# A change to a kernel

A Trainium2 kernel in raw Bass. Each change is traced through the code before it is run; then its result is given, and at the end why.

## The inputs

From the reference program:

~~~python
D_MODEL = 1024
BATCH = 1
SEQ = 512
DEPTH = 1
MEM_LEN = 256
CONV_CH = D_MODEL
CONV_K = 31
DIFF_HEADS = D_MODEL // 128
DIFF_HEAD_DIM = 64
DIFF_V_DIM = 2 * DIFF_HEAD_DIM
DIFF_WIDTH = DIFF_HEADS * DIFF_V_DIM
X_HEADS = 4
X_HEAD_DIM = D_MODEL // X_HEADS
X_WIDTH = X_HEADS * X_HEAD_DIM
N_BRANCH = 3
Q_BLOCK = 128
IN_SIZES = (
    2 * CONV_CH,
    CONV_CH,
    DIFF_WIDTH,
    DIFF_WIDTH,
    DIFF_WIDTH,
    DIFF_WIDTH,
    X_WIDTH,
    X_WIDTH,
    N_BRANCH * D_MODEL,
)
IN_COLS = sum(IN_SIZES)
IN_SPLITS = tuple(int(c) for c in np.cumsum(IN_SIZES)[:-1])
MIX_A = D_MODEL // 2
MIX_B = D_MODEL - MIX_A
CHUNK = 128
A_GROUPS = 4
A_GROUP_DIM = MIX_A // A_GROUPS
B_HEAD_DIM = 64
B_HEADS = MIX_B // B_HEAD_DIM
LORA_W = 64
LORA_A = 64
LORA_G = 160
RWKV_COLS = 3 * MIX_B + LORA_W + LORA_A + LORA_G
IN_COLS_2 = 2 * MIX_A + RWKV_COLS
FFN_HIDDEN = ((8 * D_MODEL + 3 * 256 - 1) // (3 * 256)) * 256
ALPHA = (2 * DEPTH) ** 0.25
LN_EPS = 1e-5
def setup_inputs(seed=0):
    out = dict(first_inputs(seed))
    for name, value in second_inputs(seed + 1).items():
        if name != "x":
            out[name + "_2"] = value
    return out
def setup_inputs(seed=0):
    import zlib
    import numpy as np
    out = dict(_drawn_inputs(seed))
    spreads = {}
    factors = {'mem_norm_g': 8.0,
     'conv_dw_b': 7.106,
     'conv_ln_g': 5.176,
     'conv_ln_b': 31.511,
     'diff_qn_g': 4.538,
     'diff_kn_g': 4.833,
     'lambda_q1': 3.237,
     'lambda_q2': 200.0,
     'diff_subln_g': 4.407,
     'x_qn_g': 8.0,
     'x_kn_g': 8.0,
     'emb_ln_b_2': 2.793,
     'b_ada_2': 4.839,
     'sg_ln_g_2': 29.589,
     'sg_ln_b_2': 64.0,
     'b_s_2': 7.138,
     'w_up_2': 8.0,
     'a0_2': 8.0,
     'a_up_2': 3.065,
     'k_k_2': 182.474,
     'k_a_2': 8.0,
     'r_k_2': 3.428,
     'lnx_g_2': 28.423,
     'lnx_b_2': 64.0,
     'ln1_b_2': 2.82,
     'ln2_b_2': 2.905}
    for name, (base, spread) in spreads.items():
        noise = np.random.default_rng([zlib.crc32(name.encode()), seed]).standard_normal(out[name].shape)
        drawn = base * np.exp(spread * noise) if base else spread * noise
        out[name] = __import__('jax').numpy.asarray(drawn.astype(out[name].dtype))
    for name, factor in factors.items():
        out[name] = (out[name] * factor).astype(out[name].dtype)
    return out
~~~

## The kernel

This version passes the check below. Parts that the changes do not touch are left out, as marked.

~~~python
import itertools
import math
import numpy as np
import concourse.bass as bass
from concourse import mybir
FP32 = mybir.dt.float32
FP32R = mybir.dt.float32r
ACT = mybir.ActivationFunctionType
ALU = mybir.AluOpType
AX = mybir.AxisListType.X
P = 128
D = 1024
S = 512
M = 256
KT = D // P
# ... lines 16 to 35 left out
RAW, SPLIT = 4, 3
# ... lines 37 to 48 left out
ROW_SPOT = {"emb": "even", "ln1": "odd", "ln2": "even", "sg": "sg"}
# ... lines 50 to 75 left out
        for pair in range(KT // 2):
# ... lines 77 to 91 left out
        for half, pair in KEY_PAIRS.get(n, ()):
# ... lines 93 to 147 left out
    def up(self, *key):
        self.count += self.step
        if self.counting:
            assert key not in self.value, key
            self.value[key] = self.count
        assert self.value[key] == self.count, key
        return self.sem, self.step
    def at(self, *key):
        return self.sem, self.value.get(key, 1) if self.counting else self.value[key]
# ... lines 157 to 161 left out
    def up(self):
        self.count += 1
        return self.sem, 1
# ... lines 165 to 196 left out
        self.nc, self.at, self.end = nc, at, end
# ... lines 198 to 214 left out
def build(nc, dram, out):
# ... lines 216 to 227 left out
    def signal(name, step=1):
        signals.append(Signal(nc.alloc_semaphore(name), step))
        return signals[-1]
# ... lines 231 to 247 left out
    fold = usable("fold", [P, 4, KT])
# ... lines 249 to 291 left out
    bias = [here(f"bias{n}", [P, S]) for n in range(2)]
# ... lines 293 to 420 left out
        at = COLUMN_AT[name] + n
# ... lines 422 to 438 left out
    def key_turned_bank(h, c):
        return key_places["xk turned", h][:, cut(c, M)]
# ... lines 441 to 448 left out
    def spread(ap, n):
        return ap.rearrange("p (o c) -> p o c", o=1).broadcast_to([P, n, ap.shape[1]])
    def corner(part):
        return cut(part, CHUNK), cut(part, CHUNK)
    consts = signal("consts_ready")
    pool_own = chain("pool_own")
    act_own = chain("act_own")
    dve_own = chain("dve_own")
    columns_loaded = signal("columns_loaded", 16)
    raw_loaded = [signal(f"raw{n}_loaded", 16) for n in range(RAW)]
    weight_hi, weight_lo, ada_done = signal("weight_hi"), signal("weight_lo"), signal("ada_done")
    weight_lo_pool = signal("weight_lo_pool")
    product = signal("product")
    taken = {"act": signal("taken_act"), "dve": signal("taken_dve")}
    x_loaded = [signal(f"x{t}_loaded", 16) for t in range(TT)]
    mem_loaded = [signal(f"mem{t}_loaded", 16) for t in range(MT)]
    again_loaded = [signal(f"x_again{t}_loaded", 16) for t in range(TT)]
# ... lines 466 to 472 stand in the diff
    turned, turned_hi, turned_lo = signal("turned"), signal("turned_hi"), signal("turned_lo")
    conv_tapped, conv_done = signal("conv_tapped"), signal("conv_done")
    conv_mean, conv_centred = signal("conv_mean"), signal("conv_centred")
    conv_parts, conv_parts_out = signal("conv_parts"), signal("conv_parts_out")
    conv_sq, conv_summed, conv_r = signal("conv_sq"), signal("conv_summed"), signal("conv_r")
    conv_normed, conv_silu, conv_gated = signal("conv_normed"), signal("conv_silu"), signal("conv_gated")
    branch_hi, branch_lo = signal("branch_hi"), signal("branch_lo")
    y_added, y_hi, y_lo = signal("y_added"), signal("y_hi"), signal("y_lo")
    norm_sq, norm_sum, norm_r = signal("norm_sq"), signal("norm_sum"), signal("norm_r")
    squares_added = signal("squares_added")
    norm_hi, norm_lo = signal("norm_hi"), signal("norm_lo")
    key_rooted, key_rows, key_turned = signal("key_rooted"), signal("key_rows"), signal("key_turned")
    v_hi, v_lo = signal("v_hi"), signal("v_lo")
    score, top, tops_ready = signal("score"), signal("top"), signal("tops_ready")
    expd, mixed = signal("expd"), signal("mixed")
    p_turned, p_hi, p_lo = signal("p_turned"), signal("p_hi"), signal("p_lo")
    value, o_sq, o_sum = signal("o_value"), signal("o_sq"), signal("o_sum")
# ... lines 490 to 511 left out
    def start_pass():
        progress.update(hi=0, lo=0, gains=0)
# ... lines 514 to 518 left out
    def activate(act, o, i, func, bias=0.0, scale=1.0, accum=None):
        if func in (ACT.Exp, ACT.Ln) and table[0] != LN_EXP:
            act.preload_act_table_set(LN_EXP)
            table[0] = LN_EXP
        elif func not in (ACT.Exp, ACT.Ln, ACT.Copy, ACT.Square, ACT.Identity):
            table[0] = func
        if accum is None:
            return act.activation(o, i, func, bias=bias, scale=scale)
        return act.activation(o, i, func, bias=bias, scale=scale, accum_out=accum)
# ... lines 528 to 539 left out
    def feed_hi(act, count=1):
        for _ in range(count):
            n = progress["hi"]
            if n == len(fed):
                return
            progress["hi"] += 1
# ... lines 546 to 558 left out
        return weight_lo_pool.at(u) if u in by_pool else weight_lo.at(u)
    def split_lo(engine, u, ready):
        hi, lo = weight_parts(u)
        engine.wait_ge(*weight_hi.at(u))
        engine.tensor_tensor(lo[:, :], raw[u % RAW][:, :], view(hi[:, :]), ALU.subtract).then_inc(*ready.up(u))
    def feed_lo(dve, count=1):
        for _ in range(count):
            while progress["lo"] < len(plan):
                u = progress["lo"]
                progress["lo"] += 1
                if u in by_half:
                    continue
                slot = raw[u % RAW][:, :]
                if plan[u][2] == "A":
# ... lines 573 to 578 left out
                    continue
# ... lines 580 to 591 left out
    def sync_program(sp):
# ... lines 593 to 609 left out
        for t in range(TT):
            sp.wait_ge(*row_ready.at("ln2", t, 1))
            sp.dma_start(out[cut(t), :], x_rows[t][:, :]).then_inc(*stored.up(t))
        sp.wait_ge(*stored.at(TT - 1))
    def pool_program(pool):
# ... lines 615 to 646 left out
        for h in range(HEADS):
            if h >= 2:
                pool.wait_ge(*top.at("d", h - 2, TT - 1, 1))
            pool.tensor_scalar(bias[h % 2][:, :], distance[:, :], 2.0 ** (-8.0 * (h + 1) / HEADS), None,
# ... lines 651 to 663 left out
        for half in range(2):
            pool.dma_start(rows[half][:, :], dram["emb_ln_g"][:, cut(half, 512)].broadcast_to([P, 512])).then_inc(
                *rows_loaded.up("emb", half, 0))
            pool.dma_start(rows[2 + half][:, :], dram["emb_ln_b"][:, cut(half, 512)].broadcast_to([P, 512])).then_inc(
                *rows_loaded.up("emb", half, 1))
# ... lines 669 to 691 left out
        for n in range(1, 6):
            pool.tensor_tensor(wide_levels[:, n, :], wide_levels[:, n, :], ident[:, :], ALU.add).then_inc(*levels_ready.up(n))
# ... lines 694 to 706 left out
        pool.wait_ge(*moved.at("emb", TT - 1, 1))
# ... lines 708 to 716 left out
        norm_rows("ln1")
        pool.wait_ge(*moved.at("ln1", TT - 1, 1))
        norm_rows("ln2")
    def feature_unit(pe, label, bank, rhs, width=S, mid=None, ready=None, mid_at=KT // 2):
        u = index[label]
        hi, lo = parts[turn_of[u] % SPLIT]
        pe.wait_ge(*lo_ready(u))
        for k in range(KT):
            if ready:
                pe.wait_ge(*ready(k))
            done = mm3(pe, bank[:, 0:width], (hi[:, cut(k)], lo[:, cut(k)]), (rhs[0][:, k, 0:width], rhs[1][:, k, 0:width]),
# ... lines 728 to 731 left out
    def first_units(pe, what, labels, rhs):
        use = [(unit_bank(pe, label), weight_parts(index[label])) for label in labels]
        for label in labels:
            pe.wait_ge(*lo_ready(index[label]))
        def products(g, features):
            tokens = turned_columns(g)
            for k in features:
                pe.wait_ge(*turned_lo.at(what, g, k))
                for label, (bank, (hi, lo)) in zip(labels, use):
                    done = mm3(pe, bank[:, tokens], (hi[:, cut(k)], lo[:, cut(k)]), (rhs[0][:, k, tokens], rhs[1][:, k, tokens]),
# ... lines 742 to 751 left out
    def token_steps(pe, label, pair, out_banks, lhs, bank_of):
        u = index[(*label, pair)]
        hi, lo = parts[turn_of[u] % SPLIT]
        tiles, last = TILES[label[0]], pair == KT // 2 - 1
        pe.wait_ge(*lo_ready(u))
        for t in range(tiles):
            if pair == 0:
                out_banks.append(bank_of(t))
            for j in range(2):
                k = 2 * pair + j
                done = mm3(pe, out_banks[t], (lhs[0][:, k, cut(t)], lhs[1][:, k, cut(t)]),
                           (hi[:, cut(j, 512)], lo[:, cut(j, 512)]), k == 0, k == KT - 1)
# ... lines 764 to 768 left out
    def token_rows(pe, label, out_banks, lhs, turn):
        last = KT // 2 - 1
        for t in range(TT):
            for pair in range(1, last + 1):
                if t == 0:
                    pe.wait_ge(*lo_ready(index[(*label, pair)]))
                hi, lo = parts[turn_of[index[(*label, pair)]] % SPLIT]
                for j in range(2):
                    k = 2 * pair + j
                    done = mm3(pe, out_banks[t], (lhs[0][:, k, cut(t)], lhs[1][:, k, cut(t)]),
                               (hi[:, cut(j, 512)], lo[:, cut(j, 512)]), False, k == KT - 1)
# ... lines 780 to 789 left out
    def turned_last(what, k):
        return k if what in ("x", "mem") else k | 1
    def turned_bank(what, g, k):
        return turn_places(what)[what, g, turned_last(what, k)][:, cut(k % 2, M)]
    def turned_columns(g):
        return cut(g, M)
    def pe_turn_pair(pe, what, tiles, g, pair):
        for k in (2 * pair, 2 * pair + 1):
            if k == 2 * pair or turned_last(what, k - 1) != k:
                last = turned_last(what, k)
                turn_places(what).take(pe, (what, g, last), turned_lo, what, g, last)
            for n in range(2):
                if k == 0:
                    pe.wait_ge(*row_ready.at(what, 2 * g + n))
                done = pe.transpose(turned_bank(what, g, k)[:, cut(n)], tiles[2 * g + n][:, cut(k)], ident[:, :])
            done.then_inc(*turned.up(what, g, k))
    def pe_turn_group(pe, what, tiles, g):
        for pair in range(KT // 2):
            pe_turn_pair(pe, what, tiles, g, pair)
    def pe_first_unit(pe, label):
        bank, (hi, lo) = unit_bank(pe, label), parts[turn_of[index[label]]]
        def products(g, k):
            tokens = turned_columns(g)
            pe.wait_ge(*turned_lo.at("x", g, k))
            return mm3(pe, bank[:, tokens], (hi[:, cut(k)], lo[:, cut(k)]), (h_T[0][:, k, tokens], h_T[1][:, k, tokens]),
                       k == 0, k == KT - 1)
        for pair in range(KT // 2):
# ... lines 817 to 853 left out
        bank = square_places.take(pe, "conv_sq", conv_r) if g == 0 else square_places["conv_sq"]
# ... lines 855 to 857 left out
    def pe_key_turn(pe, half):
        for t in range(MT):
            pe.wait_ge(*key_rows.at(half, t))
        for h in (2 * half, 2 * half + 1):
            key_places.take(pe, ("xk turned", h), norm_lo, "xk", h, 1)
# ... lines 863 to 877 left out
        for half, pair in KEY_PAIRS.get(n, ()):
# ... lines 879 to 899 left out
        bank = side.take(pe, ("xs", h, t), expd, "x", h, t)
# ... lines 901 to 907 left out
        bank = side.take(pe, ("xt", h, t), p_lo, "x", h, t)
# ... lines 909 to 913 left out
        bank = side.take(pe, ("xo", h, c), o_gated, "x", h, c)
# ... lines 915 to 987 left out
        bank = side.take(pe, ("dt", h, t), p_lo, "d", h, t)
# ... lines 989 to 993 left out
        bank = side.take(pe, ("do", h), o_normed, h)
# ... lines 995 to 1002 left out
        bank = stats.take(pe, ("do", h), o_r, h)
# ... lines 1004 to 1006 left out
        bank = stats.take(pe, (what, h), norm_r, what, h)
# ... lines 1008 to 1071 left out
    def pe_first_out(pe):
# ... lines 1073 to 1079 left out
        token_rows(pe, ("w_out", 1), out_banks, h_T, lambda: pe_turn_group(pe, "emb", x_rows, 0))
    def pe_second_in(pe):
        first_units(pe, "emb", EARLY[0:2], h2_T)
# ... lines 1083 to 1085 left out
        for pair in range(KT // 2):
# ... lines 1087 to 1108 left out
        bank = feature_banks(f).take(pe, ("w", f), act_f, f, "log_w")
        pe.matmul(bank, lora_w[0:HALF, cols], lora_in[0:HALF, :], start=True, stop=True).then_inc(*pe_f.up(f, "w"))
        bank = feature_banks(f).take(pe, ("a", f), act_f, f, "a")
        pe.matmul(bank, lora_w[HALF:P, cols], lora_in[HALF:P, :], start=True, stop=True).then_inc(*pe_f.up(f, "a"))
        yield
        bank = stats.take(pe, ("kk", f), dve_f, f, "clamped")
# ... lines 1115 to 1123 left out
        bank = stats.take(pe, ("bonus", f), dve_f, f, "bonus")
# ... lines 1125 to 1138 left out
        return pe.matmul(bank[lanes, cut(m, CHUNK)], lhs(m, rows), rhs(m, rows), start=True, stop=True)
    def pe_squares(pe, bank, lhs, rhs, crossed=False, turned=False):
        for m in range(8):
            for part in range(2):
                done = pe_square(pe, bank, lhs, rhs, m, cut(part ^ crossed, CHUNK), cut(part ^ turned, CHUNK))
# ... lines 1144 to 1162 left out
    def pe_chunks(pe, f):
# ... lines 1164 to 1179 left out
        for level in range(6):
# ... lines 1181 to 1187 left out
            pe_squares(pe, bank, masked(0, 0), table(X) if level else identity, turned=level > 1).then_inc(
# ... lines 1189 to 1192 left out
            if level == 0:
                yield
                continue
            if level < 5:
# ... lines 1197 to 1203 left out
                continue
# ... lines 1205 to 1213 left out
        pair = [wide.take(pe, ("GH", f, half), (act_c, dve_c)[half], f, "GH", half) for half in range(2)]
# ... lines 1215 to 1225 left out
        pair = [wide.take(pe, ("QP", f, part), dve_c, f, "Q", part) for part in range(2)]
# ... lines 1227 to 1236 left out
        pair = [wide.take(pe, ("ZY", f, part), act_c, f, "y0", part) for part in range(2)]
# ... lines 1238 to 1272 left out
        bank = state_banks(f).take(pe, ("later", f), dve_s, f, "later")
# ... lines 1274 to 1281 left out
        bank = state_banks(f).take(pe, ("mean", f), dve_s, f, "centred")
# ... lines 1283 to 1285 left out
        bank = state_banks(f).take(pe, ("var", f), act_s, f, "r")
# ... lines 1287 to 1289 left out
        bank = state_banks(f).take(pe, ("gate", f), dve_s, f, "y")
# ... lines 1291 to 1298 left out
    def head_features(features, tokens):
        return itertools.chain(features(0), features(1), tokens(0), tokens(1))
# ... lines 1301 to 1303 left out
    def rwkv_rounds(features, tokens, chunks, states, out_steps, gate_rows):
        interleave(chunks(0), chunks(1), itertools.chain(features(2), features(3)))
# ... lines 1306 to 1323 left out
        for pair in range(KT // 2 - 1):
# ... lines 1325 to 1328 left out
    def pe_second_out(pe):
# ... lines 1330 to 1334 left out
        token_rows(pe, ("w_out_2", 1), out_banks, (Mix(0), Mix(1)), lambda: pe_turn_group(pe, "ln1", x_rows, 0))
    def half_of(n, part):
        return half_slots[half_turn[n, part] % len(half_slots)]
    def pe_whole(pe, n):
        for label in ("ffn_g", "ffn_u"):
            bank = whole_places[label].take(pe, n, *((gate_taken, n) if label == "ffn_g" else (hidden_done, n)))
            for half in range(2):
                part = label[-1] + str(half)
                hi, lo = half_of(n, part)
                pe.wait_ge(*part_lo.at(n, part))
                for j in range(KT // 2):
                    k = half * (KT // 2) + j
                    done = mm3(pe, bank, (hi[:, cut(j)], lo[:, cut(j)]), (h3_T[0][:, k, :], h3_T[1][:, k, :]), k == 0, k == KT - 1)
                done.then_inc(*used.up(n, part))
    def pe_sevens(pe, n):
# ... lines 1350 to 1355 left out
        def product_of(part, bank, start=True):
            hi, lo = half_of(n, part)
# ... lines 1358 to 1360 left out
            for k in range(KT // 2):
                done = mm3(pe, bank[:, 0:M], (hi[:, cut(k)], lo[:, cut(k)]), moving(part, k), start and k == 0,
# ... lines 1363 to 1375 left out
    def pe_ffn(pe):
        first_units(pe, "ln1", EARLY[2:4], h3_T)
# ... lines 1378 to 1385 left out
        def last_product(t, half, n):
            hi, lo = parts[turn_of[index["ffn_out", n]] % SPLIT]
            return mm3(pe, out_banks[t, half], (hidden_hi_of[n][:, cut(t)], hidden_rest[n][:, cut(t)]),
                       (hi[:, cut(half, 512)], lo[:, cut(half, 512)]), False, n == FT - 1)
        for n in range(FT - SPLIT):
            u = index["ffn_out", n]
            hi, lo = parts[turn_of[u] % SPLIT]
            pe.wait_ge(*lo_ready(u))
            pe.wait_ge(*hidden_lo.at(n))
            for t in range(TT):
                for half in range(2):
                    if n == 0:
                        out_banks[t, half] = last_places.take(pe, ("ffn", t, half), row_ready, "x3", t, half)
                    done = mm3(pe, out_banks[t, half], (hidden_hi_of[n][:, cut(t)], hidden_rest[n][:, cut(t)]),
                               (hi[:, cut(half, 512)], lo[:, cut(half, 512)]), n == 0, False)
# ... lines 1401 to 1413 left out
    def act_root(act, o, i, log, scale, bias, got):
        activate(act, log, i, ACT.Ln, bias=bias, scale=scale).then_inc(*act_own.up())
        act.wait_ge(*act_own.last())
        activate(act, o, log, ACT.Exp, scale=-0.5).then_inc(*got)
    def act_square_rows(act, what, t, source, loaded):
        act.wait_ge(*loaded.at())
        activate(act, junk[:, :], source[:, :], ACT.Square, accum=spot(what, "sq", t)).then_inc(*act_own.up())
# ... lines 1421 to 1424 left out
    def act_turned(act, what, hi, gain, g, k):
        act.wait_ge(*turned.at(what, g, turned_last(what, k)))
        activate(act, hi[:, k, turned_columns(g)], turned_bank(what, g, k), ACT.Copy, scale=column(gain, k)).then_inc(
            *turned_hi.up(what, g, k))
    def act_take(act, label, o, func):
        act.wait_ge(*product.at(*label))
        activate(act, o, units[label], func).then_inc(*taken["act"].up(*label))
    def act_norm_root(act, what, h, bank, o, size, width=S):
# ... lines 1433 to 1437 left out
    def act_program(act):
# ... lines 1439 to 1450 left out
        for n in range(KT - 1):
# ... lines 1452 to 1468 left out
            if n == 0:
# ... lines 1470 to 1472 left out
                activate(act, silu_row[:, :], silu_row[:, :], ACT.Silu).then_inc(*silu_row_ready.up())
# ... lines 1474 to 1486 left out
    def act_key_squares(act, half):
        for t in range(MT):
            o = norm_ring.take(act, ("xk", half, t), key_turned, 2 * half + 1)
            act.wait_ge(*product.at("xk", half, "tile", t))
            for m in range(2):
                activate(act, o[:, cut(m, X_DIM)], key_places["xk", half, t][:, cut(m, X_DIM)], ACT.Square,
# ... lines 1493 to 1497 left out
    def act_key_hi(act, half):
        for h in (2 * half, 2 * half + 1):
            act.wait_ge(*key_turned.at(h))
            for c in range(2):
                activate(act, k_x[0][:, 2 * h + c, :], key_turned_bank(h, c), ACT.Copy, scale=column("x_kn_g", c)).then_inc(
# ... lines 1503 to 1506 left out
    def act_keys(act):
# ... lines 1508 to 1515 left out
        def silu(n):
            o = silu_ring.take(act, n, branch_lo, "conv", n)
            act.wait_ge(*conv_normed.at(n))
            activate(act, o, conv[:, n, :], ACT.Silu, bias=column("conv_ln_b", n), scale=column("conv_ln_g", n)).then_inc(
# ... lines 1520 to 1571 left out
    def act_cross(act):
        def exps(h, t):
            o = p_ring.take(act, ("x", h, t), p_turned, "x", h, t)
            act.wait_ge(*top.at("x", h, t))
            activate(act, o[:, 0:M], side["xs", h, t][:, 0:M], ACT.Exp, bias=spot("x", h % 2, t, "top"),
# ... lines 1577 to 1646 left out
    def act_differential(act):
        def exps(h, t):
            n = (t + 1) * P
            act.wait_ge(*tops_ready.at(h, t))
            for m in range(2):
                s = s_ring["s", h, t, m][:, 0:n]
                activate(act, s, s, ACT.Exp, bias=spot("d", h % 2, t, "minus", n=2)[:, m:m + 1],
# ... lines 1654 to 1681 left out
        activate(act, lam[:, 2:4], lam[:, 0:2], ACT.Exp).then_inc(*lam_exp.up())
# ... lines 1683 to 1761 left out
            for d in Y_AT_STEP.get(step, ()):
                act_y_hi(act, d)
    def act_y_hi(act, d):
        act.wait_ge(*y_added.at(2, d))
        act.activation(h_T[0][:, d, :], y_T[:, d, :], ACT.Copy).then_inc(*y_hi.up(d))
    def act_first_out(act):
        act_y_hi(act, KT - 1)
        feed_hi(act, KT - SPLIT + 2)
    def act_row_root(act, what, t, eps_column):
        act.wait_ge(*row_stat.at(what, t))
        act_root(act, spot(ROW_SPOT[what], t, "r"), spot(ROW_SPOT[what], t, "mv", n=2)[:, 1:2], spot(ROW_SPOT[what], t, "ln"), 1.0, eps_column,
                 row_root.up(what, t))
    def modulated_full(what, g, k):
        return modulated_ring[what, g, k][:, 0:M] if what == "emb" else h3_full[:, k, turned_columns(g)]
    def act_modulated(act, what, hi, n, g, features):
        def rounded(k):
# ... lines 1778 to 1792 stand in the diff
            if t == 2:
                act_modulated(act, what, hi, n, 0, range(6))
                if what == "emb":
                    feed_hi(act)
                else:
                    act_parts(act, 1, 0, 4)
        act_modulated(act, what, hi, n, 0, range(6, KT))
        act_modulated(act, what, hi, n, 1, range(KT))
        if what == "emb":
            feed_hi(act, 2)
    def act_identity(act):
        for part in range(2):
            lanes, across = corner(part)
            act.activation(ident_2[lanes, :], ident[lanes, across], ACT.Copy).then_inc(*ident_ready.up(part))
    def act_second_in(act):
        act.wait_ge(*fold_ready.at())
        act_rows(act, "emb", h2_T[0], 0)
# ... lines 1810 to 1816 left out
        for t in range(TT):
            v = sg_ring.take(act, t, sg_lo, t)
            act.wait_ge(*product.at("pv", 0, "tile", t))
            activate(act, v, side["pv", t], ACT.Gelu_apprx_tanh).then_inc(*sg_gelu.up(t))
        head = head_features(lambda f: act_features(act, f), lambda f: act_tokens(act, f))
        for i, n in enumerate(SHIFT_ORDER):
            feed_hi(act)
            act.wait_ge(*product.at("rwkv", n))
            activate(act, shift_target(n), units["rwkv", n], ACT.Copy, scale=spot("one_minus_mu", n=15)[:, n:n + 1]).then_inc(
# ... lines 1826 to 1836 left out
            if i == 4:
                act_identity(act)
                act.wait_ge(*shift_done.at(14))
                activate(act, lora_in[0:HALF, :], lora_in[0:HALF, :], ACT.Tanh).then_inc(*lora_ready.up("tanh"))
                activate(act, gd_T[:, :, :], gd_T[:, :, :], ACT.Sigmoid).then_inc(*lora_ready.up("gd"))
            head_steps(head, i)
    def act_features(act, f):
# ... lines 1844 to 1846 left out
        activate(act, f_logw[:, :], feature_banks(f)["w", f], ACT.Sigmoid, bias=column("w0_2", f)).then_inc(*act_f.up(f, "log_w"))
        act.wait_ge(*pe_f.at(f, "a"))
        activate(act, f_a[f][:, :], feature_banks(f)["a", f], ACT.Sigmoid, bias=column("a0_2", f)).then_inc(*act_f.up(f, "a"))
# ... lines 1850 to 1852 left out
        act.activation(f_sq[f][:, :], k_T[:, f, :], ACT.Square, scale=column("k_k_2", f)).then_inc(*act_f.up(f, "sq"))
        yield
        act.wait_ge(*dve_f.at(f, "before"))
        activate(act, f_logw[:, :], f_logw[:, :], ACT.Exp).then_inc(*act_f.up(f, "w_before"))
        yield
        act.wait_ge(*dve_f.at(f, "clamped"))
        activate(act, f_sq[f][:, :], f_sq[f][:, :], ACT.Ln, scale=2.0 ** LOG2_SHIFT).then_inc(*act_own.up())
        act.wait_ge(*act_own.last())
        activate(act, f_sq[f][:, :], f_sq[f][:, :], ACT.Exp, bias=SHIFT, scale=-0.5).then_inc(*act_f.up(f, "kk_r"))
# ... lines 1862 to 1864 left out
        activate(act, f_wall[:, :], f_total[:, :], ACT.Exp).then_inc(*act_f.up(f, "w_all"))
        yield
        act.wait_ge(*dve_f.at(f, "last_w"))
        activate(act, f_wall[:, :], f_total[:, :], ACT.Exp, scale=-1.0).then_inc(*act_f.up(f, "inverse"))
        yield
        act.wait_ge(*dve_f.at(f, "to_end"))
        activate(act, f_wall[:, :], f_wall[:, :], ACT.Exp).then_inc(*act_f.up(f, "end"))
# ... lines 1872 to 1979 left out
    def act_whole(act, n):
# ... lines 1981 to 1985 left out
        activate(act, gate, whole_places["ffn_g"][n], ACT.Silu).then_inc(*gate_taken.up(n))
# ... lines 1987 to 1989 left out
    def act_sevens(act, n):
# ... lines 1991 to 1999 left out
        activate(act, gate[:, lasts], gate_half, ACT.Silu).then_inc(*seven_act.up(n, "C21"))
        act_parts(act, n + 1, 4, 5)
        act.wait_ge(*used.at(n, "B21"))
        activate(act, gate[:, firsts], seven_places["B11"][n][:, 0:M], ACT.Silu).then_inc(*seven_act.up(n, "C11"))
# ... lines 2004 to 2018 left out
    def act_ffn(act):
        act_rows(act, "ln1", h3_T[0], 1)
# ... lines 2021 to 2036 left out
        for t in range(TT):
            mean, square = last_spots(t)
            act.wait_ge(*last_mean.at(t))
            activate(act, last_squares[:, :], x_rows[t][:, :], ACT.Square, bias=mean, accum=square).then_inc(*act_own.up())
# ... lines 2041 to 2046 left out
    def dve_rest(dve, o, full, hi, step):
        dve.wait_ge(*step)
        return dve.tensor_tensor(o, full, view(hi), ALU.subtract)
    def dve_turned(dve, what, pair, gain, g, k):
        dve.wait_ge(*turned_hi.at(what, g, k))
        fused(dve, pair[1][:, k, turned_columns(g)], turned_bank(what, g, k), column(gain, k),
              view(pair[0][:, k, turned_columns(g)]), ALU.mult, ALU.subtract).then_inc(*turned_lo.up(what, g, k))
# ... lines 2054 to 2060 left out
    def dve_branch_lo(dve, name, n, source):
        dve_rest(dve, branch[1][:, n, :], source, branch[0][:, n, :], branch_hi.at(name, n)).then_inc(*branch_lo.up(name, n))
# ... lines 2063 to 2065 left out
    def dve_row_stat(dve, what, t, source, pieces, done=0):
# ... lines 2067 to 2104 left out
    def dve_taps(dve, n):
# ... lines 2106 to 2112 left out
        dve.tensor_scalar(o, u[:, 0:S], weight(0), column("conv_dw_b", n), ALU.mult, ALU.add).then_inc(*dve_own.up())
        for j in range(1, CONV_K):
            dve.wait_ge(*dve_own.last())
            done = fused(dve, o, u[:, j:j + S], weight(j), o, ALU.mult, ALU.add)
# ... lines 2117 to 2145 left out
    def dve_keys(dve):
        def centre(n):
            if n == 0:
                dve.wait_ge(*conv_mean.at())
            fused(dve, conv[:, n, :], stats["mean"], -1.0 / D, conv[:, n, :], ALU.mult, ALU.add).then_inc(*conv_centred.up(n))
# ... lines 2151 to 2159 left out
        def values(half):
            for t in range(MT):
                dve_rest(dve, v_x[1][:, t, cut(half, 512)], value_places["xv", half, t], v_x[0][:, t, cut(half, 512)],
# ... lines 2163 to 2174 left out
    def dve_cross(dve):
# ... lines 2176 to 2185 left out
        def turns(h, t):
            dve_rest(dve, p_T[1][:, :, cut(t)], grid(side["xt", h, t][:, 0:M]), p_T[0][:, :, cut(t)],
                     p_hi.at("x", h, t)).then_inc(*p_lo.up("x", h, t))
        def add_squares(h):
            for c in range(2):
                dve.wait_ge(*norm_sq.at("xq", h, c))
            dve.tensor_tensor(norm_ring_q["xq", h, 0], norm_ring_q["xq", h, 0], norm_ring_q["xq", h, 1], ALU.add).then_inc(
# ... lines 2193 to 2198 left out
        def query_lo(h):
            for c in range(2):
                dve_rest(dve, q_x[h % 2][1][:, c, :], norm_ring_q["xq", h, c], q_x[h % 2][0][:, c, :],
# ... lines 2202 to 2273 left out
    def dve_add_branch(dve, b, d, gates):
# ... lines 2275 to 2278 left out
        dve.tensor_tensor(y_T[:, d, :], y_T[:, d, :], gates[d], ALU.add).then_inc(*y_added.up(b, d))
    def dve_differential(dve):
        minus_lam, q_gain, o_gain = lam[:, 5:6], lam[:, 6:7], lam[:, 7:8]
        def tops(h, t):
            n = (t + 1) * P
            found = spot("d", h % 2, t, "top", n=2)
            for m in range(2):
# ... lines 2286 to 2290 left out
                dve.tensor_tensor_reduce(out=s[:, 0:n], in0=side["ds", h, t, m][:, 0:n], in1=bias[h % 2][:, S - n:S], scale=1.0,
                                         scalar=MASKED, op0=ALU.add, op1=ALU.max,
# ... lines 2293 to 2295 left out
        def mix(h, t):
# ... lines 2297 to 2305 left out
            fused(dve, s0, s1, second, s0, ALU.mult, ALU.add).then_inc(*mixed.up("d", h, t))
        def turns(h, t):
            dve_rest(dve, a_T[1][:, 0:t + 1, cut(t)], grid(side["dt", h, t][:, 0:(t + 1) * P]), a_T[0][:, 0:t + 1, cut(t)],
                     p_hi.at("d", h, t)).then_inc(*p_lo.up("d", h, t))
        def qk_full(what, h, gain):
            dve.wait_ge(*norm_r.at(what, h))
            fused(dve, norm_ring_d[what, h], units[what, h], gain, norm_ring_d[what, h], ALU.mult, ALU.mult).then_inc(
                *taken["dve"].up(what, h))
        def qk_lo(what, h, pair):
            dve_rest(dve, pair[1][:, :], norm_ring_d[what, h], pair[0][:, :], norm_hi.at(what, h)).then_inc(*norm_lo.up(what, h))
# ... lines 2316 to 2325 left out
        dve.tensor_reduce(lam[:, 0:1], lam_in[:, 0, :], AX, ALU.add).then_inc(*dve_own.up())
        dve.tensor_reduce(lam[:, 1:2], lam_in[:, 2, :], AX, ALU.add).then_inc(*lam_sum.up())
# ... lines 2328 to 2332 left out
        dve.tensor_scalar(minus_lam, lam[:, 4:5], -LAMBDA_INIT, None, ALU.add).then_inc(*dve_own.up())
        dve.wait_ge(*dve_own.last())
        for h in range(HEADS):
# ... lines 2336 to 2367 left out
            if h in DV_AT:
                half = DV_AT[h]
                feed_lo(dve, KT // 2)
                for t in range(TT):
                    dve_rest(dve, v_d[1][:, t, :], side["dv", half, t], v_d[0][:, t, :], v_hi.at("d", half, t)).then_inc(
# ... lines 2373 to 2408 left out
    def dve_y_lo(dve, d):
        dve_rest(dve, h_T[1][:, d, :], y_T[:, d, :], h_T[0][:, d, :], y_hi.at(d)).then_inc(*y_lo.up(d))
    def dve_fold(dve):
        dve.wait_ge(*ada_done.at(index["ada", 5, KT - 1]))
        flat = mod[:, :, :].rearrange("p v k -> p (v k)")
        dve.tensor_tensor(flat, flat, vector_columns("b_ada_2", 6 * KT), ALU.add).then_inc(*dve_own.up())
        dve.tensor_scalar(spot("one_minus_mu", n=15), vector_columns("mu_shift_2", 15), -1.0, 1.0, ALU.mult, ALU.add).then_inc(
            *dve_own.up())
        dve.tensor_scalar(one_minus_ka[:, :], vector_columns("k_a_2", FW), -1.0, 1.0, ALU.mult, ALU.add).then_inc(*dve_own.up())
        dve.wait_ge(*dve_own.last())
        for n, (gain, shift, shift_v) in enumerate((("emb_ln_g_2", "emb_ln_b_2", 0), ("ln1_g_2", "ln1_b_2", 3))):
            fused(dve, fold[:, 2 * n, :], mod[:, shift_v + 1, :], 1.0, vector_columns(gain), ALU.add, ALU.mult).then_inc(
                *dve_own.up())
            fused(dve, fold[:, 2 * n + 1, :], mod[:, shift_v + 1, :], 1.0, vector_columns(shift), ALU.add, ALU.mult).then_inc(
                *dve_own.up())
        dve.wait_ge(*dve_own.last())
        dve.tensor_tensor(fold[:, 1, :], fold[:, 1, :], mod[:, 0, :], ALU.add).then_inc(*dve_own.up())
        dve.tensor_tensor(fold[:, 3, :], fold[:, 3, :], mod[:, 3, :], ALU.add).then_inc(*fold_ready.up())
    def dve_first_out(dve):
        dve_y_lo(dve, KT - 1)
        dve_fold(dve)
        def residual(t, half):
            if half == 0:
                dve.wait_ge(*again_loaded[t].at())
            dve.wait_ge(*product.at("w_out", half, "tile", t))
            bank = side["w_out", 0, t] if half == 0 else half_places["w_out", 1, t]
            rows_half = x_rows[t][:, cut(half, 512)]
            dve.tensor_tensor(rows_half, rows_half, bank, ALU.add).then_inc(*row_ready.up("x1", t, half))
            return row_ready.at("x1", t, half)
        feed_lo(dve, 4)
        for t in range(TT):
            residual(t, 0)
# ... lines 2441 to 2447 stand in the diff
            dve.wait_ge(*row_ready.at({"emb": "x1", "ln1": "x2"}[what], t, 0))
            dve_piece_stat(dve, what, t, x_rows[t], 2, 0)
            dve.wait_ge(*residual(t))
            dve_row_stat(dve, what, t, x_rows[t], 2, done=1)
            dve_row_norm(dve, what, t, x_rows[t][:, :], row_ready.up(what, t))
            if t == 2:
                for k in range(KT // 2):
                    dve_modulated(dve, what, pair, 0, k)
        for k in range(KT // 2, KT):
            dve_modulated(dve, what, pair, 0, k)
        for k in range(KT):
            dve_modulated(dve, what, pair, 1, k)
            if what == "ln1" and k % 2:
                dve_parts(dve, 1, k // 2, k // 2 + 1)
        if what == "emb":
            feed_lo(dve, 3)
    def dve_gain_rows(dve, what, t, half, gains):
# ... lines 2465 to 2467 left out
        return dve.tensor_tensor(rows_half, rows_half, gains[2 + half][:, :], ALU.add)
    def dve_second_in(dve):
        dve_rest(dve, w_sp[1][:, :], w_s[:, :], w_sp[0][:, :], wsp_hi.at()).then_inc(*wsp_lo.up())
        dve.wait_ge(*rows_loaded.at("emb", 1, 1))
        for n in range(4):
            if n >= 2:
                feed_lo(dve)
            for half in range(2):
                dve_gain_rows(dve, "emb", n, half, rows).then_inc(*moved.up("emb", n, half))
        feed_lo(dve, KT // 2)
        head = head_features(lambda f: dve_features(dve, f), lambda f: dve_tokens(dve, f))
        for i, n in enumerate(SHIFT_ORDER):
# ... lines 2480 to 2482 left out
            fused(dve, o[:, 1:S], p[:, 0:S - 1], column("mu_shift_2", n), o[:, 1:S], ALU.mult, ALU.add).then_inc(*shift_done.up(n))
            if i < TT:
                dve_spatial(dve, i)
            if 3 <= i < 3 + TT:
# ... lines 2487 to 2489 left out
                dve.tensor_tensor(s, side["sg", t], rows[2][:, :], ALU.add).then_inc(*sg_out.up(t))
                dve.wait_ge(*sg_out.at(t))
                mult(dve, grid(s), grid(s), u_T[:, :, cut(t)]).then_inc(*sg_out.up(t, "gated"))
            if 4 <= i < 4 + TT:
                t = i - 4
                dve_rest(dve, y_a[1][:, :, cut(t)], grid(s_out_ring[t]), y_a[0][:, :, cut(t)], ya_hi.at(t)).then_inc(*ya_lo.up(t))
            head_steps(head, i)
    def dve_spatial(dve, t):
# ... lines 2498 to 2506 left out
        dve.tensor_tensor(v, v, rows[1][:, :], ALU.add).then_inc(*sg_out.up(t, "shifted"))
        dve_rest(dve, v_sg[1][:, :], v, v_sg[0][:, :], sg_hi.at(t)).then_inc(*sg_lo.up(t))
    def dve_features(dve, f):
# ... lines 2510 to 2517 left out
        dve.tensor_tensor_scan(f_total[:, :], keep[:, :], f_logw[:, :], 0.0, ALU.mult, ALU.add).then_inc(*dve_f.up(f, "total"))
        dve.wait_ge(*dve_f.at(f, "total"))
        dve.tensor_tensor(f_logw[:, :], f_total[:, :], f_logw[:, :], ALU.subtract).then_inc(*dve_f.up(f, "before"))
# ... lines 2521 to 2534 left out
        dve.tensor_scalar(f_a[f][:, :], f_a[f][:, :], column("k_a_2", f), one_minus_ka[:, f:f + 1], ALU.mult, ALU.add).then_inc(
# ... lines 2536 to 2566 left out
    def dve_chunks(dve, f):
# ... lines 2568 to 2580 left out
        dve.tensor_tensor(diagonals, diagonals, spread(view(ident_2[:, :]), 8), ALU.add).then_inc(*dve_c.up(f, "unit"))
# ... lines 2582 to 2605 left out
        for part in range(2):
            dve.wait_ge(*pe_c.at(f, "QP", part))
            o = by_part(P_T, part)
            dve.tensor_tensor(o, grid(wide["QP", f, part])[:, :, CHUNK:2 * CHUNK], o, ALU.add).then_inc(*dve_c.up(f, "P", part))
        for part in range(2):
            o = by_part(grid(AR[:, f, 1, :], CHUNK), part)
            dve.tensor_tensor(o, grid(wide["QP", f, part])[:, :, 0:CHUNK], o, ALU.add).then_inc(*dve_c.up(f, "Q", part))
        yield
        yield
    def dve_states(dve, f):
        P_T, Z = chunk_state[f % 2]
        y0 = k_T[:, f, :]
        for c in range(1, NC - 1):
            dve.wait_ge(*pe_s.at(f, "state", c))
            dve.tensor_tensor(Z[:, c, :], Z[:, c, :], state_banks(f)["state", f, c][:, 0:HALF], ALU.add).then_inc(*dve_s.up(f, "state", c))
# ... lines 2621 to 2624 left out
        dve.tensor_tensor(y0[:, later], y0[:, later], state_banks(f)["later", f][:, later], ALU.add).then_inc(*dve_s.up(f, "later"))
        yield
        dve.wait_ge(*pe_s.at(f, "mean"))
        fused(dve, y0, state_banks(f)["mean", f], -1.0 / HALF, y0, ALU.mult, ALU.add).then_inc(*dve_s.up(f, "centred"))
# ... lines 2629 to 2632 left out
        dve.tensor_scalar(y0, y0, column("lnx_g_2", f), column("lnx_b_2", f), ALU.mult, ALU.add).then_inc(*dve_own.up())
        dve.wait_ge(*dve_own.last())
        dve.tensor_tensor(y0, y0, v_T[:, f, :], ALU.add).then_inc(*dve_own.up())
# ... lines 2636 to 2639 left out
        dve_rest(dve, y_b[:, f, 1, :], y0, y_b[:, f, 0, :], yb_hi.at(f)).then_inc(*yb_lo.up(f))
# ... lines 2641 to 2651 left out
    def dve_residual(dve, what, t, half, bank, gate, o):
# ... lines 2653 to 2655 left out
        return fused(dve, rows_half, rows_half, ALPHA, o, ALU.mult, ALU.add)
# ... lines 2657 to 2662 left out
    def dve_second_out(dve):
        def residual(t, half):
            dve.wait_ge(*gate_row.at(2, half))
            dve.wait_ge(*product.at("w_out_2", half, "tile", t))
            bank = side["w_out_2", 0, t] if half == 0 else half_places["w_out_2", 1, t]
            o = product_ring.take(dve, ("mix", t, half), row_ready, "x2", t, half)
            dve_residual(dve, "mix", t, half, bank, gate_tiles[2][half], o).then_inc(*row_ready.up("x2", t, half))
            return row_ready.at("x2", t, half)
        feed_lo(dve, 4 - len(OUT_FEEDS))
        for t in range(TT):
            residual(t, 0)
        feed_lo(dve, KT // 2 - SPLIT + 2)
        dve_rows(dve, "ln1", h3_T, lambda t: residual(t, 1))
    def dve_full_sum(dve, name):
        a11, a12, a21, a22 = (h3_full[:, cut(k, KT // 2), cut(g, M)] for g in range(2) for k in range(2))
        s1, s2, s3, s4 = (full_sums[f"S{n}"][:, :, :] for n in range(1, 5))
# ... lines 2679 to 2685 stand in the diff
            dve.wait_ge(*summed.at("S2"))
            dve.wait_ge(*sum_lo.at("S1"))
        dve.tensor_tensor(o, a, b, op).then_inc(*summed.up(name))
    def dve_sum(dve, name):
        dve_rest(dve, sums[name][1][:, :, :], full_sums[name][:, :, :], sums[name][0][:, :, :], sum_hi.at(name)).then_inc(*sum_lo.up(name))
    def dve_part(dve, n, part):
        hi, lo = half_of(n, part)
        dve_rest(dve, lo, part_source(n, part), hi, part_hi.at(n, part)).then_inc(*part_lo.up(n, part))
    def dve_parts(dve, n, first, last):
        if n < FT:
            for part in parts_of(n)[first:last]:
                dve_part(dve, n, part)
    def dve_weight_sum(dve, n, name):
        if n not in SEVENS:
            return
        b11, b21, b12, b22 = (raw[index[label, n] % RAW][:, cut(half, S)] for label in ("ffn_g", "ffn_u") for half in range(2))
# ... lines 2702 to 2710 left out
    def dve_gains(dve):
        for _ in range(2):
            if progress["gains"] < 2 * TT:
                t, half = divmod(progress["gains"], 2)
                progress["gains"] += 1
                dve_gain_rows(dve, "ln1", t, half, ln_rows).then_inc(*moved.up("ln1", t, half))
# ... lines 2717 to 2732 left out
    def dve_sevens(dve, n):
        up = up_tiles[n % 2]
        def added(name, o, a, part):
            bank = seven_places["T1" if part == "B22" else part][n]
            dve.wait_ge(*used.at(n, part))
            dve.tensor_tensor(o, a, bank[:, 0:M], ALU.add).then_inc(*seven_dve.up(n, name))
# ... lines 2739 to 2776 left out
    def dve_ffn(dve):
# ... lines 2778 to 2787 left out
        dve.wait_ge(*rows_loaded.at("ln1", 1, 1))
# ... lines 2789 to 2807 left out
    def dve_hidden_lo(dve, n):
        dve_rest(dve, hidden_rest[n][:, :], hidden[n][:, :], hidden_hi_of[n][:, :], hidden_hi.at(n)).then_inc(*hidden_lo.up(n))
    def dve_last_residual(dve, t, half):
        rows_half, sums = x_rows[t][:, cut(half, 512)], spot(ROW_SPOT["ln2"], t, "stats", n=12)
        dve.wait_ge(*product.at("ffn_out", FT - 1, "tile", t, half))
        dve.scalar_tensor_tensor(out=rows_half, in0=rows_half, scalar=ALPHA, in1=last_places["ffn", t, half], op0=ALU.mult, op1=ALU.add,
                                 accum_out=sums[:, half:half + 1]).then_inc(*row_ready.up("x3", t, half))
    def dve_last_centred(dve, t):
        sums, (mean, _) = spot(ROW_SPOT["ln2"], t, "stats", n=12), last_spots(t)
        dve.wait_ge(*row_ready.at("x3", t, 1))
        dve.tensor_scalar(mean, sums[:, 0:1], sums[:, 1:2], -1.0 / D, ALU.add, ALU.mult).then_inc(*last_mean.up(t))
        dve.wait_ge(*last_mean.at(t))
        for half in range(2):
            o = final_ring.take(dve, ("ffn", t, half), row_ready, "ln2", t, half)
            fused(dve, o, x_rows[t][:, cut(half, 512)], mean, ln_rows[half][:, :], ALU.add, ALU.mult).then_inc(*moved.up("ffn", t, half))
    def dve_last_rows(dve, t):
        dve.wait_ge(*row_root.at("ln2", t))
        for half in range(2):
            dve.wait_ge(*moved.at("ffn", t, half))
            fused(dve, x_rows[t][:, cut(half, 512)], final_ring["ffn", t, half], spot(ROW_SPOT["ln2"], t, "r"), ln_rows[2 + half][:, :],
                  ALU.mult, ALU.add).then_inc(*row_ready.up("ln2", t, half))
# ... lines 2829 to 2873 left out
        at = COLUMN_AT[name]
# ... lines 2875 to 2902 left out
~~~

## The check

Each version is built for the chip and then run in the instruction-level simulator with its race detector on. The run must end, and the outputs must be finite and agree with the reference within bounds. A version can fail by a data race, a semaphore race, a deadlock, NaN or inf, wrong values, a read of memory that it has not written, or a refusal by the build. The simulator fills memory that was never written with NaN and refuses most reads of bytes that still belong to an earlier tile.

## Change 1, to the kernel above

~~~diff
--- before.py
+++ after.py
@@ -466,7 +466,7 @@
     c_loaded, lam_loaded = signal("c_loaded", 16), signal("lam_loaded", 16)
     ws_loaded, lora_loaded = signal("ws_loaded", 16), signal("lora_loaded", 16)
     rows_loaded = signal("rows_loaded", 16)
-    stored, modulated = signal("out_stored", 16), signal("modulated")
+    stored, modulated, modulated_odd = signal("out_stored", 16), signal("modulated"), signal("modulated_odd")
     weight_scaled, last_mean = signal("weight_scaled"), signal("last_mean")
     silu_row_ready = signal("silu_row_ready")
     rooted, row_squared = signal("row_rooted"), signal("row_squared")
@@ -1778,15 +1778,22 @@
             act.wait_ge(*modulated.at(what, g, k))
             act.activation(hi[:, k, turned_columns(g)], modulated_full(what, g, k), ACT.Copy).then_inc(*turned_hi.up(what, g, k))
         for k in features:
+            gain, shift = fold[:, 2 * n, k:k + 1], fold[:, 2 * n + 1, k:k + 1]
+            if k % 2 and what == "ln1":
+                act.wait_ge(*turned.at(what, g, turned_last(what, k)))
+                rounded(k - 1)
+                activate(act, hi[:, k, turned_columns(g)], turned_bank(what, g, k), ACT.Identity, bias=shift, scale=gain).then_inc(
+                    *turned_hi.up(what, g, k))
+                continue
             if what == "emb":
                 modulated_ring.take(act, (what, g, k), turned_lo, what, g, k)
-            full = modulated_full(what, g, k)
             act.wait_ge(*turned.at(what, g, turned_last(what, k)))
-            activate(act, full, turned_bank(what, g, k), ACT.Identity, bias=fold[:, 2 * n + 1, k:k + 1],
-                     scale=fold[:, 2 * n, k:k + 1]).then_inc(*modulated.up(what, g, k))
-            if k > features[0]:
+            activate(act, modulated_full(what, g, k), turned_bank(what, g, k), ACT.Identity, bias=shift, scale=gain).then_inc(
+                *modulated.up(what, g, k))
+            if what == "emb" and k > features[0]:
                 rounded(k - 1)
-        rounded(features[-1])
+        if what == "emb":
+            rounded(features[-1])
     def act_rows(act, what, hi, n):
         for t in range(TT):
             act_row_root(act, what, t, EPS5)
@@ -2441,7 +2448,13 @@
         feed_lo(dve, KT // 2 - SPLIT + 2)
         dve_rows(dve, "emb", h2_T, lambda t: residual(t, 1))
     def dve_modulated(dve, what, pair, g, k):
-        dve_rest(dve, pair[1][:, k, turned_columns(g)], modulated_full(what, g, k), pair[0][:, k, turned_columns(g)],
+        full = modulated_full(what, g, k)
+        if k % 2 and what == "ln1":
+            dve.wait_ge(*turned.at(what, g, turned_last(what, k)))
+            dve.tensor_scalar(full, turned_bank(what, g, k), fold[:, 2, k:k + 1], fold[:, 3, k:k + 1], ALU.mult, ALU.add).then_inc(
+                *modulated_odd.up(g, k))
+            dve.wait_ge(*modulated_odd.at(g, k))
+        dve_rest(dve, pair[1][:, k, turned_columns(g)], full, pair[0][:, k, turned_columns(g)],
                  turned_hi.at(what, g, k)).then_inc(*turned_lo.up(what, g, k))
     def dve_rows(dve, what, pair, residual):
         for t in range(TT):
@@ -2679,7 +2692,8 @@
         o, a, b, op = {"S1": (s1, a21, a22, ALU.add), "S2": (s2, s1, a11, ALU.subtract), "S3": (s3, a11, a21, ALU.subtract),
                        "S4": (s4, a12, s2, ALU.subtract)}[name]
         if name == "S1":
-            dve.wait_ge(*modulated.at("ln1", 1, KT - 1))
+            dve.wait_ge(*modulated.at("ln1", 1, KT - 2))
+            dve.wait_ge(*modulated_odd.at(1, KT - 1))
         elif name == "S2":
             dve.wait_ge(*summed.at("S1"))
         elif name == "S4":
~~~

### Trace

**Step 1. The hunks.**
- Signal line: adds a semaphore `modulated_odd`, step 1.
- `act_modulated`: for `what == "ln1"` and odd `k`, ACT no longer writes `h3_full`. It writes `hi[:, k, ...]` straight from the PSUM bank. Even `k` is rounded in the following odd trip. The "emb" path keeps its order.
- `dve_modulated`: for "ln1" and odd `k`, DVE reads `turned_bank` with `fold[:, 2]` and `fold[:, 3]`, writes `h3_full[:, k, ...]`, increments and waits `modulated_odd`, then subtracts.
- `dve_full_sum`: S1 waits `modulated("ln1", 1, 6)` and `modulated_odd(1, 7)`, replacing `modulated("ln1", 1, 7)`.

**Step 2. Signal bookkeeping.** `up` asserts that each key is met at the same count in both passes. The ACT calls use `range(6)`, `range(6, KT)` and `range(KT)`. Each starts even and has even length, so every even `k` has an odd successor in its own call.

For ln1, g=0, `range(6)`:
- k=0: wait `turned(0,1)`, write full 0, `modulated` up.
- k=1: wait `turned(0,1)`, `rounded(0)` (`turned_hi` up for 0), hi 1 (`turned_hi` up for 1).
- k=2: full 2. k=3: `rounded(2)`, hi 3. k=5: `rounded(4)`, hi 5.

The second call gives 6 and 7, and g=1 gives 0 to 7. `turned_hi` thus rises in k order as before, and no even slice is left unrounded, although the last `rounded(features[-1])` is now for "emb" only.

`modulated` has keys 0, 2, 4, 6 for ln1, so `at("ln1", 1, KT - 2)` is key 6 and exists. `modulated_odd` rises on DVE alone: (0,1), (0,3) at t == 2, then (0,5), (0,7), then (1,1) to (1,7). The awaited (1,7) is the last. A user of `modulated.at("ln1", ..., odd)` in unprinted lines would break; none is printed.

**Step 3. "emb" path.** With `what == "emb"`, the first `if` is false for every k, take and wait keep their order, `rounded(k - 1)` follows the activation, and the last `rounded` runs. In `dve_modulated` only the name `full` is new. Nothing changes.

**Step 4. Operands of the new instructions.** ACT writes `hi` with Identity, a bias column and a scale column, from PSUM. The old full write took the same operands, and `act_turned` writes the hi half from the same kind of bank. DVE `tensor_scalar` has one PSUM tensor input, two pointer scalars from `fold` (one dtype), and SBUF output `h3_full`, which ACT used to write. Only one tensor input is from PSUM, so the Trainium skill's PSUM rule about two such inputs is not touched. With n = 1, ACT uses columns 2n = 2 and 3, the same as DVE's literal 2 and 3.

**Step 5. Values.** ACT computes one fused multiply-add and rounds into hi. DVE may round its product before the sum, so its full may differ in a last bit. The subtraction takes DVE's full less ACT's hi, so hi + lo reproduces DVE's full. The difference is of fp32 size, harmless.

**Step 6. Does DVE see `fold`?** DVE itself wrote `fold[:, 2]` and `[:, 3]` in `dve_fold`, the last with `fold_ready.up()`. The Trainium skill (VectorE page) warns that program order does not secure a same-engine read after write. Here `act_second_in` begins with `act.wait_ge(*fold_ready.at())`, and DVE then waits on later ACT signals, such as `turned_hi` for "emb", long before ln1. For column 2, `dve.wait_ge(*dve_own.last())` stands between its write and the last instruction. That chain closes it.

**Step 7. Read after write on `h3_full`.** DVE writes the odd slice, increments `modulated_odd(g,k)` and waits for it before `dve_rest` reads `full`. For even slices `dve_rest` waits `turned_hi(k)`, incremented by the rounding that itself waited on `modulated(k)`. S1 reads a21 and a22, g=1, k 0–7: the even slices stand behind `modulated("ln1",1,6)`, the odd behind `modulated_odd(1,7)`. S2 and S3 read a11 (g=0) and S4 a12; on DVE after S1's waits, all of these slices are covered.

**Step 8. Write after read on `h3_full`'s earlier bytes.** Could the new writer run ahead of an old ACT reader of the same space? At t == 2, DVE has passed `dve_row_norm`, whose scale comes from `row_root`, raised by ACT; ACT is FIFO. It also waits `turned`, the very wait that guarded ACT's write. The placement lines are left out, but no ordering through PE is lost.

**Step 9. When is the PSUM bank given back?** `turn_places(what).take(pe, ..., turned_lo, what, g, last)` makes PE wait for `turned_lo` at the odd k. The bank's readers for k = 0, 1 are now ACT full 0, ACT hi 1 and DVE full 1. `turned_lo(1)` follows `turned_hi(1)`, which is ACT's completed read of hi 1; before it ACT had waited on `modulated(0)`. DVE's read completed before `modulated_odd` was passed. All three are finished before PE writes again.

**Step 10. Two engines in one bank.** `turned_bank` gives k even columns 0:256 and k odd 256:512 of one 2 KiB bank. `turned_last` is `k | 1`, so no PE write overlaps a read.

DVE at k=1 comes after its k=0 `dve_rest`, which waited `turned_hi(0)`; ACT's full-0 read is done by then. But ACT's next instruction is the hi 1 read, and DVE's full 1 read waits only on `turned(0,1)`. Both read columns 256:512 with nothing between them. The Trainium skill's PSUM page counts read against read from ScalarE and VectorE as a collision on silicon.

Whether the simulator's detector counts two reads is not printed. `act_key_hi` gives a hint: it reads `key_turned_bank(h, 0)` then `(h, 1)` in one bank, released by `norm_lo`. A DVE read of c=0 could fall beside ACT's c=1 there, but those DVE lines are left out. No bytes change under either reader, so values are unaffected. This stays open.

**Step 11. Deadlock.** DVE's new waits are `turned`, which `turned_hi` already implied, and its own signal. ACT rounds even k earlier than before: formerly `rounded(3)` came after the wait for `turned(0,5)`, now hi 3 needs only `turned(0,3)`. At t == 2 DVE frees pairs 0 and 1 as before. No cycle is added.

**Step 12. Weighing.** Counts, keys, ordering, operands and values close. The riskiest new access is DVE's read of `turned_bank` beside ACT's; its reuse is closed by `turned_lo` in `take`, and only a read-against-read bank rule could refuse it. A pass is the likelier forecast, with a bank conflict the first alternative.

Verdict before the run: it passes the check (chance of passing: 73 in 100).

### Result

The version failed with a data race.

~~~text
PsumBankConflict: PSUM bank conflict (core 0): DVE READ(bank4) and the earlier Activation READ(bank4) both use PSUM bank 4, partitions 0-31, and nothing orders them: the earlier instruction is Activation instruction #830 and engine DVE is only synchronized with Activation instructions through #829.
Prior Instruction I-2874 : ACT Activation out=[dt.float32r@h3_T_hi_196_set+512:[[4096, 128], [1, 256]]] in=[dt.float32@bank4_set+256:[[512, 128], [1, 256]], dt.float32@fold_74_set+25:[[32, 128], [1, 1]], dt.float32@fold_74_set+17:[[32, 128], [1, 1]], 0] func=ActivationFunctionType.Identity  update:S[turned_hi]++1
Current Instruction I-6304 : DVE TensorScalarPtr wait:S[turned]>=42 out=[dt.float32@h3_full_260_set+512:[[4096, 128], [1, 256]]] in=[dt.float32@bank4_set+256:[[512, 128], [1, 256]], dt.float32@fold_74_set+17:[[32, 128], [1, 1]], dt.float32@fold_74_set+25:[[32, 128], [1, 1]]] op0=AluOpType.mult reverse0=False op1=AluOpType.add reverse1=False apply_transpose=False is_tensor_scalar_addr=False is_scalar_tensor_tensor=False is_tensor_tensor_scan=False negate_second_output=False  update:S[modulated_odd]++1
~~~

## Trying a fix

Step 10 found it. Bank4 offset 256 and fold columns 17 and 25 mean ln1, k=1. DVE's `turned` >= 42 wait leaves Activation #830, the hi read, unordered. DVE must wait for `turned_hi` at k before its bank read; `dve_modulated` alone needs mending.

~~~diff
--- before.py
+++ after.py
@@ -2451,5 +2451,5 @@
         full = modulated_full(what, g, k)
         if k % 2 and what == "ln1":
-            dve.wait_ge(*turned.at(what, g, turned_last(what, k)))
+            dve.wait_ge(*turned_hi.at(what, g, k))
             dve.tensor_scalar(full, turned_bank(what, g, k), fold[:, 2, k:k + 1], fold[:, 3, k:k + 1], ALU.mult, ALU.add).then_inc(
                 *modulated_odd.up(g, k))
~~~

ACT raises `turned_hi` for odd k after both of its reads of the bank, and had itself waited for the transposes. PE rewrites the bank only after `turned_lo`, which follows DVE's read. No count changes, and `dve_rest` already needed this signal, so no cycle appears. What remains is a left-out reader or reuse of `h3_full` that counted on ACT as the writer, or a value bound; both look unlikely. Chance of passing: 88 in 100.

The patched version passed the check.

The run confirms that waiting for `turned_hi` at odd `k` before DVE's bank read is enough for the check; the patched version was not run on a chip. This cures the fault: the two reads now have an order. It gives up the overlap of DVE's read with ACT's `hi` read, which two engines may not have in the same bank and quadrants, and keeps the whole split of work. The forecast's fears about `h3_full` and the value bound did not come true.

## Why change 1 failed

Two engines need an order on one PSUM bank and quadrant even when both only read. The Trainium skill's PSUM page states it: overlapping ScalarE and VectorE reads raised `PSUM_COLLISION` and mostly returned wrong data, so a chip could do the same here. Before the change ACT alone read this bank on the modulated path, and DVE read `modulated_full` in SBUF.

The trace in hindsight. Step 10 cited the collision rule for the exact pair, then left it open because the detector's treatment of two reads was not printed. The message shows that it counts them.

"No bytes change under either reader, so values are unaffected" does not hold on a chip: the same page measured wrong data for colliding readers. The `act_key_hi` comparison leaned on left-out DVE lines. Printed code gave a better one: `dve_turned` begins with `dve.wait_ge(*turned_hi.at(what, g, k))` before DVE reads what ACT read. The patched version puts the same wait in `dve_modulated`.

Step 12 called the conflict only "the first alternative", although no wait ordered the pair; its claim that "ordering" closes was false for this pair. Step 9's bank release holds.

To carry over. When a change gives a second engine its own read of a PSUM bank in a 32-partition quadrant that the first engine also reads, check that a semaphore orders it against the first engine's read; a shared wait on the PE producer does not, and read against read still collides.
